# A change to a kernel

A Trainium2 kernel in raw Bass for eight cores. Each change is traced through the code before it is run; then its result is given, and at the end why.

## The inputs

From the reference program:

~~~python
D_MODEL = 2048
BATCH = 1
SEQ = 128
DEPTH = 1
DEC_BATCH = 1
DEC_SEQ = 512
PAST_LEN = 128
GRID_W = 64
D_A = 1024
H_B = 32
HEAD_DIM = 64
D_B = H_B * HEAD_DIM
LORA_W = 96
LORA_A = 96
LORA_G = 256
N_DIR = 2
PEER_HEADS = 8
N_KEYS = 128
N_EXPERTS = N_KEYS * N_KEYS
D_KEY = 256
HALF_KEY = D_KEY // 2
PEER_TOPK = 16
TOKEN_BLOCK = 128
RMS_EPS = 1e-6
GN_EPS = 64e-5
IN_WIDTHS = (D_A, D_A, D_A, D_B, D_B, D_B, LORA_W, LORA_W, LORA_A, LORA_A, LORA_G, D_MODEL, D_MODEL)
D_IN = 3 * D_A + 3 * D_B + 2 * LORA_W + 2 * LORA_A + LORA_G + 2 * D_MODEL
kernel_name = "hybrid_conv_rwkv7_peer_prefix_dit"
_drawn_inputs = setup_inputs
def setup_inputs(seed: int = 0) -> dict:
    key = jax.random.key(seed)
    ks = iter(jax.random.split(key, 32))
    nrm = lambda shape, s: jax.random.normal(next(ks), shape, jnp.float32) * s
    L = DEPTH
    return {
        "x_prompt": nrm((BATCH, SEQ, D_MODEL), 1.0),
        "x_sample": nrm((DEC_BATCH, DEC_SEQ, D_MODEL), 1.0),
        "state_rwkv": nrm((DEC_BATCH, L, N_DIR, H_B, HEAD_DIM, HEAD_DIM), 0.5),
        "c": nrm((DEC_BATCH, D_MODEL), 1.0),
        "c_ctx": nrm((D_MODEL,), 1.0),
        "w_ada": nrm((L, D_MODEL, 6 * D_MODEL), 0.5 * D_MODEL ** -0.5),
        "b_ada": nrm((L, 6 * D_MODEL), 0.01),
        "norm1_g": 1.0 + nrm((L, D_MODEL), 0.1),
        "norm2_g": 1.0 + nrm((L, D_MODEL), 0.1),
        "w_in": nrm((L, D_MODEL, D_IN), D_MODEL ** -0.5),
        "conv_w": nrm((L, 3, D_A), 0.5),
        "w_out_a": nrm((L, D_A, D_MODEL), D_A ** -0.5),
        "w0": nrm((L, N_DIR, D_B), 1.0),
        "w_up": nrm((L, N_DIR, LORA_W, D_B), 0.5 * LORA_W ** -0.5),
        "a0": nrm((L, N_DIR, D_B), 0.1),
        "a_up": nrm((L, N_DIR, LORA_A, D_B), 0.5 * LORA_A ** -0.5),
        "g_up": nrm((L, LORA_G, D_B), LORA_G ** -0.5),
        "k_k": 0.85 + nrm((L, D_B), 0.05),
        "k_a": 1.0 + nrm((L, D_B), 0.05),
        "r_k": nrm((L, H_B, HEAD_DIM), 0.1),
        "ln_g": 1.0 + nrm((L, D_B), 0.1),
        "ln_b": nrm((L, D_B), 0.01),
        "w_o": nrm((L, D_B, D_MODEL), D_B ** -0.5),
        "w_mix": nrm((L, D_MODEL, D_MODEL), D_MODEL ** -0.5),
        "w_q": nrm((L, D_MODEL, PEER_HEADS * D_KEY), D_MODEL ** -0.5),
        "sub_keys": nrm((L, 2, PEER_HEADS, N_KEYS, HALF_KEY), HALF_KEY ** -0.5),
        "u_tab": nrm((L, N_EXPERTS, D_MODEL), D_MODEL ** -0.5),
        "v_tab": nrm((L, N_EXPERTS, D_MODEL), 0.5),
        "final_g": 1.0 + nrm((D_MODEL,), 0.1),
    }
def setup_inputs(seed=0):
    import zlib
    import numpy as np
    out = dict(_drawn_inputs(seed))
    spreads = {}
    factors = {'state_rwkv': 8.0, 'b_ada': 2.871, 'k_k': 26.677, 'ln_g': 4.888, 'ln_b': 47.477}
    for name, (base, spread) in spreads.items():
        noise = np.random.default_rng([zlib.crc32(name.encode()), seed]).standard_normal(out[name].shape)
        drawn = base * np.exp(spread * noise) if base else spread * noise
        out[name] = __import__('jax').numpy.asarray(drawn.astype(out[name].dtype))
    for name, factor in factors.items():
        out[name] = (out[name] * factor).astype(out[name].dtype)
    return out
~~~

## The kernel

This version passes the check below. Parts that the changes do not touch are left out, as marked.

~~~python
from contextlib import ExitStack
import numpy as np
import concourse.bass as bass
from concourse import mybir
F32 = mybir.dt.float32
F32R = mybir.dt.float32r
U32 = mybir.dt.uint32
ALU = mybir.AluOpType
ACT = mybir.ActivationFunctionType
AX = mybir.AxisListType
P = 128
N_CORES = 8
# ... lines 13 to 20 left out
HEAD = 64
# ... lines 22 to 51 left out
UNITS = 2 * PAIRS
# ... lines 53 to 56 left out
class WeightStream:
# ... lines 58 to 66 left out
    def load(self, sync, r, slot):
        if r:
            sync.wait_ge(self.lo_done, 2 * r + slot - 1)
        sync.dma_start(self.raw[:, slot, :], self.dram[2 * r + slot]).then_inc(self.loaded[slot], 16)
    def split_hi(self, act, r, slot):
        act.wait_ge(self.loaded[slot], 16 * r + 16)
        if r:
            act.wait_ge(self.used, 2 * r + slot - 1)
        act.activation(self.hi[:, slot, :], self.raw[:, slot, :], ACT.Copy).then_inc(self.hi_done, 1)
    def split_lo(self, dve, r, slot):
        dve.wait_ge(self.hi_done, 2 * r + slot + 1)
        dve.tensor_tensor(self.lo[:, slot, :], self.raw[:, slot, :], self.hi[:, slot, :].bitcast(F32),
                          ALU.subtract).then_inc(self.lo_done, 1)
    def products(self, pe, r, slot, out, x_hi, x_lo, columns):
        pe.wait_ge(self.lo_done, 2 * r + slot + 1)
        for k in range(UK):
            w_hi = self.hi[:, slot, k * P:(k + 1) * P]
            w_lo = self.lo[:, slot, k * P:(k + 1) * P]
            for n, (w, x) in enumerate(((w_hi, x_hi), (w_hi, x_lo), (w_lo, x_hi))):
                for bank, t0, t1 in columns:
                    last = pe.matmul(out[:, bank, 0:t1 - t0], w, x[:, slot * UK + k, t0:t1],
                                     start=(slot == 0 and k == 0 and n == 0),
                                     stop=(slot == 1 and k == UK - 1 and n == 2))
# ... lines 90 to 96 left out
def modulation(nc, io, mod, cond_rows):
# ... lines 98 to 102 left out
    with ExitStack() as ctx:
        sb = lambda name, *shape: ctx.enter_context(nc.sbuf_tensor("m_" + name, [P, *shape], F32))
        sem = lambda name: nc.alloc_semaphore("m_" + name)
# ... lines 106 to 133 left out
        def _(act):
# ... lines 135 to 137 left out
            for i in range(N):
# ... lines 139 to 141 left out
                act.activation(sums[:, i % 2, :], ps[:, i % 2, :], ACT.Copy).then_inc(copied, 1)
# ... lines 143 to 187 left out
def norm(nc, io, name, x, gain, scale, shift, out_hi, out_lo, x_dram):
    with ExitStack() as ctx:
        sb = lambda n, *shape: ctx.enter_context(nc.sbuf_tensor(name + n, [P, *shape], F32))
        sem = lambda n: nc.alloc_semaphore(name + n)
# ... lines 192 to 207 left out
        def _(act):
# ... lines 209 to 217 left out
            for k in range(KT):
                act.wait_ge(shifted, 2 * (k + 1))
                act.activation(out_hi[:, k, :], out[:, k % 2, :], ACT.Copy).then_inc(hi_done, 1)
# ... lines 221 to 256 left out
def in_scan_order(kind):
    bank, first, end = kind[-1]
    n = NT if kind is ALL_COLUMNS else end - first
# ... lines 260 to 263 left out
def project(nc, io, name, dram, tiles, x_hi, x_lo, late=None):
    with ExitStack() as ctx:
        sem = lambda n: nc.alloc_semaphore(name + n)
# ... lines 267 to 282 left out
        def _(sync):
            if late:
                sync.dma_start(bias[:], io["b_ada"]).then_inc(bias_loaded, 16)
            for r in range(N):
                for slot in range(2):
                    ws.load(sync, r, slot)
# ... lines 289 to 294 left out
        def _(pe):
            for r in range(N):
                if r >= 2:
                    pe.wait_ge(copied, r - 1)
                for slot in range(2):
                    ws.products(pe, r, slot, ps[:, r % 2], x_hi, x_lo, tiles[r][1])
        @block.scalar
        def _(act):
            for slot in range(2):
                ws.split_hi(act, 0, slot)
            for r in range(N):
                if r + 1 < N:
                    for slot in range(2):
                        ws.split_hi(act, r + 1, slot)
# ... lines 309 to 326 left out
        def _(dve):
            for slot in range(2):
                ws.split_lo(dve, 0, slot)
            for r in range(N):
                for slot in range(2):
                    if r + 1 < N:
                        ws.split_lo(dve, r + 1, slot)
                    m = 2 * r + slot
# ... lines 335 to 342 left out
TOK = 64
NS, NCH = 7, 13
CH_OWN_A, CH_FA, CH_FB, CH_BA, CH_BB, CH_OWN_B = range(7, 13)
STEPS_IN_CHAIN = 7
K_B, K_K, K_V, K_A, K_W = range(5)
SLOT_F, SLOT_B, SLOT_OWN = range(3)
DIRS_OF = ((0, 1), (0, 1), (0, 1), (0, 1), (0,), (1,), (0, 1))
W_STACKS = ((0, 1, 2, 3), (4, 5, 6))
BATCHES = ((0, 1, 2, 3), (4, 5, 6))
LEVELS_DONE = 5
PT_INDEX = {**{c: c for c in range(STEPS_IN_CHAIN)}, CH_FB: 7, CH_BB: 8}
Q_INDEX = {**{c: c for c in range(STEPS_IN_CHAIN)}, CH_FA: 7, CH_FB: 8, CH_BA: 9, CH_BB: 10}
WITH_READ = ((CH_OWN_A, 0), (CH_FB, 1), (CH_BB, 2), (CH_OWN_B, 3))
OUT_SLOT = {CH_FA: SLOT_F, CH_FB: SLOT_F, CH_BA: SLOT_B, CH_BB: SLOT_B, CH_OWN_A: SLOT_OWN, CH_OWN_B: SLOT_OWN}
PREP_PE = ("w0", "w1", "a0", "a1", "sq0", "sq1", "cum00", "cum01", "cum10", "cum11")
PREP_ACT = ("square0", "square1", "sg0", "sg1", "aa0", "aa1", "log0", "log1", "root0", "root1",
# ... lines 359 to 364 stand in the diff
    return tuple(c for c in (2 * s, 2 * s + 1) if c < NCH)
def rwkv(nc, io, s_stored):
    W = UNITS * HEAD
    with ExitStack() as ctx:
        def sb(name, *shape, dt=F32):
            return ctx.enter_context(nc.sbuf_tensor("r_" + name, [P, *shape], dt))
        sem = lambda name: nc.alloc_semaphore("r_" + name)
        masks, causal = sb("masks", LEVELS_DONE + 1, TOK), sb("causal", 2, TOK)
# ... lines 373 to 380 left out
        sg = sb("sg", NS, W)
# ... lines 382 to 384 left out
        tok = sb("tok", NS, 5, W)
        ka, m = sb("ka", NS, UNITS, TOK), sb("m", NS, UNITS, TOK)
        brkr = sb("brkr", 3, 2, 2, PAIRS, TOK)
# ... lines 388 to 390 left out
        read_t, o_tok, bonus = sb("read_t", 4, PAIRS, TOK), sb("o_tok", 3, W), sb("bonus", 3, W)
# ... lines 392 to 396 left out
        bank = ctx.enter_context(nc.psum_tensor("r_bank", [P, 6, 512], F32))
        aux = ctx.enter_context(nc.psum_tensor("r_aux", [P, 2, 512], F32))
        CHAIN_BANK, O_BANKS, SEL_BANK = aux[:, 0], (aux[:, 1], aux[:, 0]), aux[:, 1]
# ... lines 400 to 407 left out
        ro_out, read_in, o_in = sem("ro_out"), sem("read_in"), sem("o_in")
# ... lines 409 to 414 left out
        after = lambda names, i, name: len(names) * i + names.index(name) + 1
# ... lines 416 to 420 left out
        half = lambda f: slice(f * TOK, (f + 1) * TOK)
        cols = lambda c: slice(c * TOK, (c + 1) * TOK)
        out_cols = lambda c: slice((c - CH_OWN_A) * TOK, (c - CH_OWN_A + 1) * TOK)
        unit = lambda p, h: slice(p * P + h * HEAD, p * P + (h + 1) * HEAD)
        q_of = lambda p, h: 2 * h + p
        both = lambda t: t.rearrange("p (a n) -> p a n", a=2)
        PH = ((0, 0), (0, 1), (1, 0), (1, 1))
        HALF_V = NV // 2
        aux_low = aux[:, :, 0:HALF_V]
        LOW_PARTS = ((0, HALF_V, (0, 1)), (HALF_V, 512, (0, 1)), (512, 640, (0,)), (640, 768, (1,)), (768, NV, (0, 1)))
        aux_place = lambda t0, t1: aux[:, t0 // HALF_V, t0 % HALF_V:t0 % HALF_V + t1 - t0]
        pq_first = lambda s: 4 if s % 2 == 0 else 2
        pq_bank = lambda s, f: bank[:, pq_first(s) + f]
        pq_pair = lambda s: bank[:, pq_first(s):pq_first(s) + 2]
        batch_stacks = lambda b: slice(BATCHES[b][0], BATCHES[b][-1] + 1)
        def pair_of(level, product, b):
            n = (4 * (level - 1) + 2 * product + b) % 3
            return bank[:, 2 * n:2 * n + 2].rearrange("p a n -> p (a n)")
        def in_pair(level, product, b):
            n = len(BATCHES[b]) * W
            return pair_of(level, product, b)[:, 0:n]
        def decay_low_pe(pe, i, n):
# ... lines 443 to 450 left out
            for s in W_STACKS[n]:
                rows = stack_rows(s)
                place = aux[0:rows, s % 4 // 2, (s % 2) * W:(s % 2 + 1) * W].rearrange("p (a n) -> p a n", a=PAIRS)
                for d in DIRS_OF[s]:
                    last = pe.matmul(place, low[:, 0, d, s * P:s * P + rows], up[:, :, d, :],
# ... lines 456 to 464 left out
        def squares_pe(pe, i, p):
            wait_act(pe, i, f"square{p}")
            wait_act(pe, i, "log0" if p else "aa1")
            for a in range(2):
                last = pe.matmul(aux[:, a, 0:HALF_V], head_ones[:], root(p)[:, a * HALF_V:(a + 1) * HALF_V],
                                 start=True, stop=True)
            last.then_inc(prep_pe, 1)
        def cumulate_pe(pe, i, p, n):
            wait_act(pe, i, "log1" if (p, n) == (0, 0) else f"em{p}0" if n else "em01")
            for s in W_STACKS[n]:
                for c in chunks_of(s):
                    f = c % 2
                    last = pe.matmul(aux[:, f, (s % 4) * P:(s % 4 + 1) * P], sg[half(f), s, p * P:(p + 1) * P], lm[half(f), :],
                                     start=True, stop=True)
            last.then_inc(prep_pe, 1)
        PREP_STEPS = (lambda pe, i: decay_low_pe(pe, i, 0), lambda pe, i: decay_low_pe(pe, i, 1),
# ... lines 481 to 484 left out
        def turn_pe(pe, i, s):
# ... lines 486 to 493 left out
            for k, src in enumerate((b_t, k_t, kv, a_t)):
                if s == NS - 1 and k < K_V:
                    continue
                for p in range(PAIRS):
                    of = src[:, p, 1, s * P:s * P + rows] if k == K_V else src[:, p, s * P:s * P + rows]
                    last = pe.transpose(bank[0:rows, k // 2, (k % 2) * W + p * P:(k % 2) * W + (p + 1) * P], of, ident[:])
            last.then_inc(t_out, 1)
        def products_pe(pe, i, s):
            if s:
                pe.wait_ge(set_in, NS * i + s)
                pe.wait_ge(m_in, NS * i + s)
            elif i:
# ... lines 506 to 512 stand in the diff
                        f = c % 2
                        pe.matmul(bank[half(f), 2 + h, p * TOK:(p + 1) * TOK], k_t[half(h), p, cols(c)], a_t[half(h), p, cols(c)],
                                  start=True, stop=True)
            for n, left in enumerate((b_t, k_t)):
                for p in range(PAIRS):
                    for h in range(2):
                        for c in chunks_of(s):
                            if c in OUT_SLOT:
# ... lines 521 to 523 left out
            for p in range(PAIRS):
                for h in range(2):
                    for c in chunks_of(s):
# ... lines 527 to 529 left out
        def first_w_pe(pe, i, n):
# ... lines 531 to 536 left out
            for s in (2 * n, 2 * n + 1):
                if s < NS:
                    for p, h in PH:
                        for c in chunks_of(s):
                            f, at = c % 2, (s % 2) * W + unit(p, h).start
                            last = pe.matmul(bank[half(f), 4 + n % 2, at:at + HEAD], ka[half(f), s, q_of(p, h), :],
                                             tok[half(f), s, K_V, unit(p, h)], start=True, stop=True)
            last.then_inc(w_out, 1)
        def bonus_pe(pe, i):
            pe.wait_ge(w_in, 4 * i + 3)
            for p in range(PAIRS):
                for rows, slot, t0, n in ((slice(0, P), SLOT_F, TOK, P), (slice(0, P), SLOT_B, 3 * TOK, P),
                                          (half(1), SLOT_OWN, 0, TOK), (half(0), SLOT_OWN, 5 * TOK, TOK)):
                    at = slot * UNITS + 2 * p
# ... lines 551 to 553 left out
        def inverse_pe(pe, i, prep):
            for level in range(1, LEVELS_DONE + 1):
                for b, stacks in enumerate(BATCHES):
                    done = 2 * (level - 1) + b
                    pe.wait_ge(x_ready, 10 * i + done + 1)
                    pe.wait_ge(ml_done, 10 * i + done + 1)
                    if level == 1:
                        pe.wait_ge(tok_in if b == 0 else set_in, NS * (i + 1))
                    for s in stacks:
                        for q in range(UNITS):
                            for f in range(len(chunks_of(s))):
                                at = ((s % 4) * UNITS + q) * TOK
# ... lines 566 to 572 stand in the diff
                        pe.wait_ge(bonus_in, i + 1)
                        pe.wait_ge(w_in, 4 * (i + 1))
                    pe.wait_ge(mx_in, 10 * i + done + 1)
                    for s in stacks:
                        for q in range(UNITS):
                            for f in range(len(chunks_of(s))):
                                at = ((s % 4) * UNITS + q) * TOK
# ... lines 580 to 586 stand in the diff
                pe.wait_ge(xt_ready, 12 * i + 11 + b)
            if s < 2:
                pe.wait_ge(w_in, 4 * (i + 1))
            else:
                pe.wait_ge(g_in, NS * i + s - 1)
            for p, h in PH:
                for c in chunks_of(s):
                    f = c % 2
                    place = bank[half(f), s % 2, :].rearrange("p (k n) -> p k n", k=2)[:, :, unit(p, h)]
                    last = pe.matmul(place, xt[half(f), s, q_of(p, h), :], tok[half(f), s, K_A:K_W + 1, unit(p, h)],
                                     start=True, stop=True)
            last.then_inc(g_out, 1)
        def carry_pe(pe, i, s):
# ... lines 600 to 610 left out
            tk = lambda f, k, p, h: tok[half(f), s, k, unit(p, h)]
            for p in range(PAIRS):
                for x_, h_ in ((0, 0), (1, 1), (0, 1), (1, 0)):
                    for c in chunks_of(s):
                        if c % 2 == x_ and c in PT_INDEX:
                            last = pe.matmul(pq_bank(s, x_)[half(h_), p * HEAD:(p + 1) * HEAD], tk(x_, K_A, p, h_), tk(x_, K_B, p, h_),
                                             start=True, stop=True)
                for left, right in ((K_B, K_W), (K_K, K_V)):
                    for x_, h_ in ((0, 0), (1, 1), (0, 1), (1, 0)):
                        for c in chunks_of(s):
                            if c % 2 == x_ and c in Q_INDEX:
                                last = pe.matmul(pq_bank(s, x_)[half(h_), P + p * HEAD:P + (p + 1) * HEAD],
                                                 tk(x_, left, p, h_), tk(x_, right, p, h_), start=(left == K_B), stop=(left == K_K))
            if s < NS - 1:
                last.then_inc(pq_out, 1)
            for c, n in WITH_READ:
                if c // 2 == s:
                    f = c % 2
                    for p, h in PH:
# ... lines 630 to 647 stand in the diff
                    for p, h in PH:
                        pe.matmul(CHAIN_BANK[half(h), (1 + d) * P + p * HEAD:(1 + d) * P + (p + 1) * HEAD],
                                  pt[half(h), PT_INDEX[at + 1], p, :], qs[half(h), Q_INDEX[at], p, :], start=True, stop=True)
            else:
                pe.wait_ge(step_in, STEPS_IN_CHAIN * i + c)
            for p, h in PH:
                last = pe.matmul(CHAIN_BANK[half(h), p * HEAD:(p + 1) * HEAD], pt[half(h), c, p, :], s_hat[half(h), c % 2, p, :],
                                 start=True, stop=True)
            last.then_inc(step_out, 1)
        def outputs_pe(pe, i):
# ... lines 658 to 660 left out
            state = {CH_OWN_A: lambda h, p: s_a[half(h), p, :], CH_OWN_B: lambda h, p: s_hat[half(h), STEPS_IN_CHAIN % 2, p, :],
                     CH_FB: lambda h, p: qs[half(h), Q_INDEX[CH_FA], p, :], CH_BB: lambda h, p: qs[half(h), Q_INDEX[CH_BA], p, :]}
            for p in range(PAIRS):
                for c, n in WITH_READ:
                    for h in range(2):
                        at = OUT_SLOT[c] * P + p * HEAD
# ... lines 667 to 669 left out
        def select_pe(pe, i):
            pe.wait_ge(o_added, i + 1)
            for p in range(PAIRS):
                for s, src in enumerate((o_tok, bonus)):
                    of = src[:, :, p * P:(p + 1) * P]
                    t0 = (2 * p + s) * P
                    pe.matmul(SEL_BANK[:, t0:t0 + OWN_S], of[:, SLOT_OWN], sel_own[:], start=True, stop=True)
                    pe.matmul(SEL_BANK[:, t0 + OWN_S:t0 + NO], of[:, SLOT_F], sel_p[:, 0:OWN_P], start=True, stop=False)
                    last = pe.matmul(SEL_BANK[:, t0 + OWN_S:t0 + NO], of[:, SLOT_B], sel_p[:, OWN_P:], start=False, stop=True)
            last.then_inc(sel_out, 1)
        def prepare_act(act, k, i):
            if k == 0:
# ... lines 682 to 687 left out
                act.activation(sg[:, 0:4].rearrange("p s n -> p (s n)"), aux[:].rearrange("p a n -> p (a n)"), ACT.Sigmoid
                               ).then_inc(prep_act, 1)
            if k == 1:
                wait_pe(act, i, "w1")
                act.activation(sg[:, 4:6].rearrange("p s n -> p (s n)"), aux[:, 0], ACT.Sigmoid)
                act.activation(sg[0:TOK, 6], aux[0:TOK, 1, 0:W], ACT.Sigmoid).then_inc(prep_act, 1)
# ... lines 694 to 705 left out
            if k >= 6:
# ... lines 707 to 711 left out
                if n == 0:
                    act.activation(by_half(flat[:, 0:8]), aux[:].rearrange("p a (s t) -> p a s t", t=P), ACT.Exp, scale=DECAY_RATE)
                    act.activation(e_l[:, p, 0:TOK], aux[:, 1, 3 * P:3 * P + TOK], ACT.Exp, scale=-DECAY_RATE).then_inc(prep_act, 1)
                else:
                    four = aux[:, :, 0:2 * P].rearrange("p a (s t) -> p a s t", t=P)
                    act.activation(by_half(flat[:, 8:12]), four, ACT.Exp, scale=DECAY_RATE)
                    act.activation(flat[:, 12], aux[:, 0, 2 * P:3 * P], ACT.Exp, scale=DECAY_RATE)
                    act.activation(e_l[:, p, TOK:5 * TOK].rearrange("p (s a t) -> p a s t", a=2, t=TOK), four[:, :, :, 0:TOK],
                                   ACT.Exp, scale=-DECAY_RATE)
                    act.activation(e_l[:, p, 5 * TOK:], aux[:, 0, 2 * P:2 * P + TOK], ACT.Exp, scale=-DECAY_RATE).then_inc(prep_act, 1)
# ... lines 722 to 726 left out
        def turn_act(act, i, s):
            act.wait_ge(t_out, NS * i + s + 1)
            if s < NS - 1:
                act.activation(tok[:, s, K_B:K_W].rearrange("p k n -> p (k n)"), bank[:, 0:2].rearrange("p a n -> p (a n)"), ACT.Copy
                               ).then_inc(tok_in, 1)
            else:
                act.activation(tok[0:TOK, s, K_V:K_W].rearrange("p k n -> p (k n)"), bank[0:TOK, 1], ACT.Copy).then_inc(tok_in, 1)
            act.wait_ge(b_out, NS * i + s + 1)
            rows = slice(0, stack_rows(s))
            act.activation(m[rows, s].rearrange("p (h a) t -> p h (a t)", a=2), bank[rows, 4:6, 0:P], ACT.Copy).then_inc(m_in, 1)
        def first_w_act(act, i, n):
            act.wait_ge(w_out, 4 * i + n + 1)
            if n < 3:
                act.activation(tok[:, 2 * n:2 * n + 2, K_W, :], bank[:, 4 + n % 2].rearrange("p (s n) -> p s n", s=2), ACT.Copy
                               ).then_inc(w_in, 1)
            else:
                act.activation(tok[0:TOK, 6, K_W, :], bank[0:TOK, 5, 0:W], ACT.Copy).then_inc(w_in, 1)
        def inverse_act(act, i, prep):
            for level in range(1, LEVELS_DONE + 1):
                for b in range(2):
                    done = 2 * (level - 1) + b
                    act.wait_ge(mx_out, 10 * i + done + 1)
                    if level > 1:
# ... lines 750 to 764 stand in the diff
            if i >= 2:
                act.wait_ge(own_stored[i % 2], 16 * (i // 2))
            act.activation(picked[:, i % 2], SEL_BANK.rearrange("p (a s t) -> p a s t", a=PAIRS, s=2)[:, :, :, 0:NO],
                           ACT.Copy).then_inc(sel_in, 1)
        def prepare_dve(dve, k, i):
            step = lambda instruction: instruction.then_inc(prep_dve, 1)
            if k == 5:
                for p in range(PAIRS):
                    wait_act(dve, i, f"root{p}")
                    if i:
                        dve.wait_ge(b_out, NS * i)
                    step(dve.scalar_tensor_tensor(a_t[:, p], kv[:, p, 0, :], param(PAIRS * i + p, 0), root(p), ALU.mult, ALU.mult))
            if k in (7, 9):
                p = (k - 7) // 2
                chunks = lambda t: t.rearrange("p (c t) -> p c t", t=TOK)
                wait_act(dve, i, f"em{p}1")
                wait_pool(dve, i, f"aa_kk{p}")
                step(dve.tensor_tensor(chunks(a_t[:, p]), chunks(a_t[:, p]), em[:, p, :, 1, :], ALU.mult))
                step(dve.scalar_tensor_tensor(chunks(b_t[:, p]), chunks(b_t[:, p]), -1.0, em[:, p, :, 0, :], ALU.mult, ALU.mult))
                step(dve.tensor_tensor(r_t[:, i % 2, p], r_in[:, p], e_l[:, p], ALU.mult))
        def finish_prepare_dve(dve, i):
            step = lambda instruction: instruction.then_inc(prep_dve, 1)
            chunks = lambda t: t.rearrange("p (c t) -> p c t", t=TOK)
            for p in range(PAIRS):
                wait_pool(dve, i, f"kd{p}")
                step(dve.tensor_tensor(chunks(k_t[:, p]), chunks(aa[:, p]), em[:, p, :, 0, :], ALU.mult))
                step(dve.scalar_tensor_tensor(rkd[:, p], r_in[:, p], param(PAIRS * i + p, 3), aa[:, p, CH_OWN_A * TOK:],
                                              ALU.mult, ALU.mult))
            step(dve.reciprocal(e_h[:, i % 2], em[:, :, :, 0, TOK - 1]))
        def products_dve(dve, i, s):
# ... lines 795 to 797 left out
            outs = [c for c in chunks_of(s) if c in OUT_SLOT]
# ... lines 799 to 806 left out
            dve.tensor_tensor(brkr[at, OUT_SLOT[outs[-1]]].rearrange("p h k a t -> p h (k a) t"),
                              bank[at, 2:4, P:3 * P].rearrange("p h (k t) -> p h k t", t=TOK),
                              causal[at, 1, None, None, :].to_broadcast((n, 2, 2 * PAIRS, TOK)), ALU.mult).then_inc(set_in, 1)
        def bonus_dve(dve, i):
            dve.wait_ge(bonus_out, i + 1)
            for n, (rows, slots, src) in enumerate(((slice(0, P), slice(0, 2), tok[:, 4:6, K_V, :]),
                                                    (half(1), slice(2, 3), tok[half(1), 3:4, K_V, :]),
                                                    (half(0), slice(2, 3), tok[half(0), 6:7, K_V, :]))):
# ... lines 815 to 819 left out
        def first_inverse_dve(dve, i, b):
            stacks, at = BATCHES[b], batch_stacks(b)
            shape = (P, len(stacks), UNITS, TOK)
            dve.wait_ge(m_in, NS * i + stacks[-1] + 1)
            dve.tensor_tensor(xt[:, at], m[:, at], masks[:, 0, None, None, :].to_broadcast(shape), ALU.mult).then_inc(xt_part, 1)
            dve.wait_ge(xt_part, 2 * i + b + 1)
            dve.tensor_tensor(xt[:, at], xt[:, at], eye64[:, None, None, :].to_broadcast(shape), ALU.add).then_inc(xt_ready, 1)
            dve.wait_ge(xt_ready, 12 * i + b + 1)
            flat = lambda t: t[:, at].rearrange("p s q t -> p (s q t)")
# ... lines 829 to 835 stand in the diff
                    dve.wait_ge(add_out, 10 * i + done + 1)
                    dve.tensor_tensor(flat(xt), flat(xt), in_pair(level, 1, b), ALU.add).then_inc(xt_ready, 1)
# ... lines 838 to 844 stand in the diff
            by = lambda t: t.rearrange("p f (a v) -> p f a v", a=PAIRS)
            n, f = len(pts), pts[0] % 2
            dve.tensor_tensor(pt[:, PT_INDEX[pts[0]]:PT_INDEX[pts[0]] + n], by(pq_pair(s)[:, f:f + n, 0:P]),
                              eye64[:, None, None, :].to_broadcast((P, n, PAIRS, HEAD)), ALU.add).then_inc(pt_in, 1)
            n = len(q_s)
            if s == 0:
                dve.wait_ge(coef, 9 * i + 8)
            scale = c_q[:, :, q_s[0]:q_s[0] + n].rearrange("p a c -> p c a")[:, :, :, None]
            dve.tensor_tensor(qs[:, Q_INDEX[q_s[0]]:Q_INDEX[q_s[0]] + n], by(pq_pair(s)[:, 0:n, P:2 * P]),
                              scale.to_broadcast((P, n, PAIRS, HEAD)), ALU.mult).then_inc(q_in, 1)
        def finish_carry_dve(dve, i):
            for p in range(PAIRS):
                if p == 0:
# ... lines 858 to 864 stand in the diff
            dve.tensor_tensor(read_t[:, 3], pq_bank(NS - 1, 0)[:, 0:P].rearrange("p (a t) -> p a t", a=PAIRS),
                              r_of[:, 2, :, 1, :], ALU.add).then_inc(read_in, 1)
        def chain_dve(dve, i, c):
            now, to = CHAIN_BANK[:, 0:P].rearrange("p (a v) -> p a v", a=PAIRS), (c + 1) % 2
            dve.wait_ge(step_out, STEPS_IN_CHAIN * i + c + 1)
            if c % 2:
                for p in range(PAIRS):
                    last = dve.scalar_tensor_tensor(s_hat[:, to, p, :], now[:, p], hop[:, p, c:c + 1], qs[:, c, p, :], ALU.mult, ALU.add)
# ... lines 873 to 890 left out
            for p in range(PAIRS):
                if n:
                    last = dve.scalar_tensor_tensor(s_a[:, p, :], z[:, p, :], c_a[:, p, n:n + 1], s_a[:, p, :], ALU.mult, ALU.add)
                else:
                    last = dve.tensor_scalar(s_a[:, p, :], z[:, p, :], c_a[:, p, 0:1], None, ALU.mult)
            last.then_inc(s_a_done, 1)
            if c == 0:
                dve.wait_ge(final_part, i + 1)
                dve.tensor_tensor(s_out[:], s_out[:], qs[:, Q_INDEX[CH_FB]:Q_INDEX[CH_BB] + 1:2], ALU.add).then_inc(s_final, 1)
        def outputs_dve(dve, i):
            dve.wait_ge(o_out, i + 1)
            by_pair = lambda t: t.rearrange("p o (a h v) -> p o a h v", a=PAIRS, h=2)
            place = lambda h, rows: O_BANKS[h][rows, 0:3 * P].rearrange("p (o a v) -> p o a v", o=3, a=PAIRS)
            for h in range(2):
                out = by_pair(o_tok[half(1)])[:, :, :, h, :]
                dve.tensor_tensor(out, out, place(h, half(1)), ALU.add)
                out = by_pair(o_tok[half(0)])[:, SLOT_OWN, :, h, :]
                last = dve.tensor_tensor(out, out, place(h, half(0))[:, SLOT_OWN], ALU.add)
            last.then_inc(o_added, 1)
        def inverse_pool(pool, i, prep):
            for level in range(1, LEVELS_DONE + 1):
                for b, stacks in enumerate(BATCHES):
                    if level == 1:
                        pool.wait_ge(m_in, NS * i + stacks[-1] + 1)
                    else:
                        pool.wait_ge(mx_out, 10 * i + 2 * (level - 2) + b + 1)
                    n = len(stacks)
                    pool.tensor_tensor(m_l[:, b, 0:n], m[:, batch_stacks(b)],
                                       masks[:, level, None, None, :].to_broadcast((P, n, UNITS, TOK)), ALU.mult).then_inc(ml_done, 1)
                if level == 2:
                    coefficients_pool(pool, i)
                if level in (4, 5):
                    prep(level - 4)
        def coefficients_pool(pool, i):
# ... lines 925 to 938 left out
            step(pool.tensor_tensor(hop[:, :, 6:7], h[:, :, 6:7], h[:, :, CH_OWN_B:CH_OWN_B + 1], ALU.mult))
            pool.tensor_tensor(c_a[:], c_a[:], h[:, :, CH_OWN_A:CH_OWN_A + 1].to_broadcast((P, PAIRS, 4)), ALU.mult)
            step(pool.tensor_tensor(c_b[:, :, 3:4], h[:, :, CH_OWN_B:CH_OWN_B + 1], over(ends[:, 3:4], 1), ALU.mult))
# ... lines 942 to 960 left out
        def _(pe):
            pe.wait_ge(const_loaded, 16 * CONSTS)
            pe.wait_ge(ready, READY)
            for step in PREP_STEPS:
                step(pe, 0)
            for s in range(NS):
                turn_pe(pe, 0, s)
                products_pe(pe, 0, s)
            for n in range(4):
                first_w_pe(pe, 0, n)
# ... lines 971 to 977 stand in the diff
                    carry_pe(pe, i, s - 1)
                carry_pe(pe, i, NS - 1)
                for s in range(NS):
                    chain_pe(pe, i, s)
                    if more:
                        turn_pe(pe, i + 1, s)
                        products_pe(pe, i + 1, s)
                outputs_pe(pe, i)
                if more:
# ... lines 987 to 989 left out
                if more:
                    bonus_pe(pe, i + 1)
        @block.scalar
        def _(act):
            act.wait_ge(const_loaded, 16 * CONSTS)
            act.wait_ge(ready, READY)
            for k in range(len(PREP_STEPS)):
                prepare_act(act, k, 0)
            for s in range(NS):
                turn_act(act, 0, s)
            for n in range(4):
# ... lines 1001 to 1007 stand in the diff
                        turn_act(act, i + 1, s)
                    for n in range(4):
                        first_w_act(act, i + 1, n)
                select_act(act, i)
        @block.vector
        def _(dve):
            dve.wait_ge(const_loaded, 16 * CONSTS)
            dirs, lora = b_t[:], em[:].rearrange("p a c m t -> p (a c m t)").rearrange("p (n t) -> p n t", n=4)
# ... lines 1016 to 1026 left out
            dve.tensor_scalar(lm[:, TOK:], causal[:, 0], -1.0, 0.5, ALU.mult, ALU.add).then_inc(ready, 1)
            dve.wait_ge(ready, READY)
            for k in range(len(PREP_STEPS)):
                prepare_dve(dve, k, 0)
            finish_prepare_dve(dve, 0)
            for s in range(NS):
                products_dve(dve, 0, s)
            for b in range(2):
                first_inverse_dve(dve, 0, b)
# ... lines 1036 to 1042 stand in the diff
                        dve.wait_ge(bonus_out, i + 1)
                        finish_prepare_dve(dve, i + 1)
                finish_carry_dve(dve, i)
                for s in range(NS):
# ... lines 1047 to 1057 stand in the diff
        def _(pool):
            pool.wait_ge(const_loaded, 16 * CONSTS)
            pool.wait_ge(ready, READY)
            for k in range(2):
                prepare_pool(pool, k, 0)
            for i in range(N_GROUPS):
                inverse_pool(pool, i, lambda k: prepare_pool(pool, k, i + 1) if i + 1 < N_GROUPS else None)
        @block.sync
# ... lines 1066 to 1120 left out
def finish_rwkv(nc, io, gd, y):
    PIECES = ((0, 6), (6, 12), (12, 16))
    with ExitStack() as ctx:
        sb = lambda s, *shape: ctx.enter_context(nc.sbuf_tensor("f_" + s, [P, *shape], F32))
        sem = lambda s: nc.alloc_semaphore("f_" + s)
# ... lines 1126 to 1212 left out
def norm_own(nc, io, name, x, n, groups, gain, scale, shift, out, x_dram=None, out_dram=None, stored=None, ws=None):
    QUARTERS, KQ = 4, KT // 4
    with ExitStack() as ctx:
        sb = lambda s, *shape: ctx.enter_context(nc.sbuf_tensor(name + s, [P, *shape], F32))
        sem = lambda s: nc.alloc_semaphore(name + s)
# ... lines 1218 to 1284 left out
def conv_own(nc, io, ws, h, z_out):
    with ExitStack() as ctx:
        sb = lambda s, *shape: ctx.enter_context(nc.sbuf_tensor("a_" + s, [P, *shape], F32))
        sem = lambda s: nc.alloc_semaphore("a_" + s)
# ... lines 1289 to 1325 left out
        def _(act):
            for j in range(ZT):
# ... lines 1328 to 1330 left out
                act.activation(c[:, j % 2, 0:width(j)], ps[:, j % 2, 0, 0:width(j)], ACT.Copy).then_inc(c_copied, 1)
# ... lines 1332 to 1352 left out
def gates_own(nc, io, ws, h, z, gated_a, gate_b, gd):
    UNITS = 5
    with ExitStack() as ctx:
        sem = lambda s: nc.alloc_semaphore("g_" + s)
# ... lines 1357 to 1398 left out
def merge_own(nc, io, ws, y, gated_a, gate_b, merged):
    with ExitStack() as ctx:
        sem = lambda s: nc.alloc_semaphore("mg_" + s)
# ... lines 1402 to 1424 left out
def mix_own(nc, io, ws, merged, gate1, x1):
    with ExitStack() as ctx:
        sem = lambda s: nc.alloc_semaphore("mx_" + s)
# ... lines 1428 to 1449 left out
def top_experts(nc, io, ws, h2, picks):
# ... lines 1451 to 1453 left out
    with ExitStack() as ctx:
        tok = lambda n, *shape, dt=F32: ctx.enter_context(nc.sbuf_tensor("t_" + n, [NO, *shape], dt))
        sem = lambda n: nc.alloc_semaphore("t_" + n)
# ... lines 1457 to 1459 left out
        iota, scores, rest = tok("iota", TOPK), tok("scores", 2, NB, N_KEYS), tok("rest", NB, N_KEYS)
        val, idx, idx_f = tok("val", 2, NB, TOPK), tok("idx", 2, NB, TOPK, dt=U32), tok("idx_f", 2, NB, TOPK)
        cand, cand_rest = tok("cand", NB, TOPK * TOPK), tok("cand_rest", NB, TOPK * TOPK)
        top, pos = tok("top", NB, TOPK), tok("pos", NB, TOPK, dt=U32)
        ab, ab_f = tok("ab", 2, NB, TOPK, dt=U32), tok("ab_f", 2, NB, TOPK)
        chosen = tok("chosen", 2, NB * TOPK, TOPK)
        carrier = tok("carrier", TOPK)
        res, total = tok("res", 3, NB, TOPK), tok("total", NB)
# ... lines 1468 to 1502 left out
        def _(act):
            for r in range(2 * H):
# ... lines 1505 to 1508 left out
                act.activation(q[:, half, :], q_ps[:, half, 0:NO], ACT.Copy).then_inc(q_copied, 1)
# ... lines 1510 to 1512 left out
                act.activation(scores[:, half, 0], s_ps[0:NO, half, 0:N_KEYS], ACT.Copy).then_inc(s_copied, 1)
# ... lines 1514 to 1594 left out
def experts_own(nc, io, h2, picks, x1, gate2):
    SLOTS = 4
    HALF_D = D // 2
    with ExitStack() as ctx:
        sb = lambda s, *shape, dt=F32: ctx.enter_context(nc.sbuf_tensor("e_" + s, [P, *shape], dt))
        sem = lambda s: nc.alloc_semaphore("e_" + s)
# ... lines 1601 to 1610 left out
        h_ps = ctx.enter_context(nc.psum_tensor("e_h_ps", [P, 2, HALF_D], F32))
# ... lines 1612 to 1639 left out
        def _(pe):
# ... lines 1641 to 1648 left out
            def spread_h(t):
                pe.wait_ge(one_ready, t + 1)
                for half in range(2):
# ... lines 1652 to 1655 left out
                    for c in range(2):
                        col = slice(half * HALF_D + c * 512, half * HALF_D + (c + 1) * 512)
                        place = h_ps[:, half, c * 512:(c + 1) * 512]
                        pe.matmul(place, pick_one[:, t % 2, :], h_hi[:, col], start=True, stop=False)
                        last = pe.matmul(place, pick_one[:, t % 2, :], h_lo[:, col], start=False, stop=True)
# ... lines 1661 to 1686 left out
        def _(act):
            act.wait_ge(turned, 1)
            act.activation(weights[:], o_ps[:, 1, 0:NO], ACT.Copy).then_inc(weights_ready, 1)
            act.wait_ge(h_turned, 1)
            for half in range(2):
                act.activation(h_hi[:, half * HALF_D:(half + 1) * HALF_D], h_ps[:, half, :], ACT.Copy).then_inc(hi_done, 1)
# ... lines 1693 to 1697 left out
            for c in range(4):
                act.activation(out_rows[:, c * 512:(c + 1) * 512], o_ps[0:NO, c, :], ACT.Copy).then_inc(out_copied, 1)
# ... lines 1700 to 1747 left out
def program(nc, io):
    y_stored, state_stored = nc.alloc_semaphore("y_stored"), nc.alloc_semaphore("state_stored")
    with ExitStack() as outer:
# ... lines 1751 to 1754 left out
        with ExitStack() as ctx:
# ... lines 1756 to 1759 left out
            with nc.sbuf_tensor("x_in", [P, KT, NT], F32) as x:
                phase(norm, nc, io, "n1_", x, io["norm1_g"], scale1, shift1, h_hi, h_lo, x_dram=io["x"])
            phase(project, nc, io, "lr", io["w_lora"],
                  [(io["lora"][n], ALL_COLUMNS, (ACT.Tanh, ACT.Copy)[n // 2]) for n in range(4)], h_hi, h_lo)
            phase(project, nc, io, "kvr", io["w_kvr"],
                  [(io["kv"][n], ALL_COLUMNS, ACT.Copy) for n in range(2 * NJ)]
                  + [(io["r"][n], OUT_COLUMNS, ACT.Copy) for n in range(NJ)], h_hi, h_lo, late=(mod, cond_rows))
# ... lines 1767 to 1771 left out
        with nc.sbuf_tensor("h_own", [P, KT, NE], F32) as h_own, nc.sbuf_tensor("z_own", [P, ZT, WIDE], F32) as z_own:
            with nc.sbuf_tensor("x_ext", [P, KT, NE], F32) as x_ext:
# ... lines 1774 to 1777 left out
        with nc.sbuf_tensor("y_own", [P, KT, WIDE], F32) as y_own, nc.sbuf_tensor("merged", [P, KT, WIDE], F32) as merged:
# ... lines 1779 to 1781 left out
        with (nc.sbuf_tensor("h2", [P, KT, WIDE], F32) as h2,
              nc.sbuf_tensor("picks", [NO, 3, PEER_HEADS, TOPK], F32) as picks):
# ... lines 1784 to 1786 left out
        with nc.sbuf_tensor("y_out", [P, KT, NO], F32) as y_out:
# ... lines 1788 to 1802 left out
    before, after = max(p - 1, 0), min(p + OWN_P, T_PROMPT - 1)
# ... lines 1804 to 1806 left out
    first, last = float(core > 0), float(core < N_CORES - 1)
# ... lines 1808 to 1826 left out
def layout(x_prompt, x_sample, state_rwkv, c, c_ctx, w_ada, b_ada, norm1_g, norm2_g, w_in, conv_w,
# ... lines 1828 to 1854 left out
    level = lambda l: (i[:, None] >> (l + 1) == i >> (l + 1)) & (i[:, None] >> l & 1 == 0) & (i >> l & 1 == 1)
    f["r_masks"] = np.stack([level(l) for l in range(LEVELS)], 1).astype(np.float32)
# ... lines 1857 to 1873 left out
def kernel(**inputs):
# ... lines 1875 to 1880 left out
    io = {n: nc.dram_tensor("in_" + n, a.shape, mybir.dt.from_np(a.dtype), kind="ExternalInput").ap()
          for n, a in {**shared, **own[0]}.items()}
    for n, shape in SCRATCH.items():
        io[n] = nc.dram_tensor("s_" + n, shape, F32, kind="Internal").ap()
    for n, shape in OUTPUTS.items():
        io[n] = nc.dram_tensor("out_" + n, shape, F32, kind="ExternalOutput").ap()
# ... lines 1887 to 1894 left out
~~~

## The check

Each version is built for the chip and then run in the instruction-level simulator with its race detector on. The run must end, and the outputs must be finite and agree with the reference within bounds. A version can fail by a data race, a semaphore race, a deadlock, NaN or inf, wrong values, a read of memory that it has not written, or a refusal by the build. The simulator fills memory that was never written with NaN and refuses most reads of bytes that still belong to an earlier tile.

## Change 1, to the kernel above

~~~diff
--- before.py
+++ after.py
@@ -359,6 +359,7 @@
             "em00", "em01", "em10", "em11", "rate0", "rate1")
 PREP_DVE = ("kk0", "kk1", "a_t0", "b_t0", "r_t0", "a_t1", "b_t1", "r_t1", "k_t0", "rkd0", "k_t1", "rkd1", "e_h")
 PREP_POOL = ("aa_kk0", "aa_kk1", "kd0", "kd1")
+PREP_AT = {0: 0, 2: 1, 4: 2, 6: 3, 8: 4, 9: 5, 11: 6, 12: 7, 13: 8, 15: 9}
 def stack_rows(s):
     return P if s < NS - 1 else TOK
 def chunks_of(s):
@@ -506,7 +507,7 @@
                 pe.wait_ge(q_in, 6 * i)
                 pe.wait_ge(pt_in, 6 * i)
                 pe.wait_ge(read_in, i)
-                pe.wait_ge(o_in, i)
+                pe.wait_ge(o_in, 2 * i)
             for p in range(PAIRS):
                 for h in range(2):
                     for c in chunks_of(s):
@@ -566,7 +567,7 @@
                                 last = pe.matmul(pair_of(level, 0, b)[half(f), at:at + TOK], m_l[half(f), b, s % 4, q, :],
                                                  x[half(f), s, q, :], start=True, stop=True)
                     last.then_inc(mx_out, 1)
-                prep(2 * (level - 1))
+                    prep(4 * (level - 1) + b)
                 for b, stacks in enumerate(BATCHES):
                     done = 2 * (level - 1) + b
                     if level == 1 and b == 0:
@@ -580,7 +581,7 @@
                                 last = pe.matmul(pair_of(level, 1, b)[half(f), at:at + TOK], t_sb[half(f), s, q, :], xt[half(f), s, q, :],
                                                  start=True, stop=True)
                     last.then_inc(add_out, 1)
-                prep(2 * (level - 1) + 1)
+                    prep(4 * (level - 1) + 2 + b)
         def solve_pe(pe, i, s):
             b = s // 4
             if s in (0, 4):
@@ -630,18 +631,20 @@
                         place = (aux[half(h), 1, n * P + p * TOK:n * P + (p + 1) * TOK] if f else
                                  pq_bank(s, 0)[half(h), p * TOK:(p + 1) * TOK])
                         last = pe.matmul(place, tk(f, K_A, p, h), brkr[half(f), OUT_SLOT[c], h, 0, p, :], start=True, stop=True)
-            for c in chunks_of(s) if s in (4, 5) else (CH_OWN_A, CH_OWN_B) if s == NS - 1 else ():
-                f, slot = c % 2, OUT_SLOT[c]
-                for p, h in PH:
-                    place = (aux[half(f), 0, slot * W:(slot + 1) * W] if slot != SLOT_OWN else pq_bank(s, 1)[half(f), 0:W])[:, unit(p, h)]
-                    pe.matmul(place, brkr[half(f), slot, h, 0, p, :], tok[half(f), c // 2, K_W, unit(p, h)], start=True, stop=False)
-                    last = pe.matmul(place, brkr[half(f), slot, h, 1, p, :], tok[half(f), c // 2, K_V, unit(p, h)], start=False, stop=True)
-            if s == NS - 1:
+            pair = chunks_of(s) if s in (4, 5) else (CH_OWN_B, CH_OWN_A) if s == NS - 1 else ()
+            for p, h in PH if pair else ():
+                for n, kind in ((0, K_W), (1, K_V)):
+                    for c in pair:
+                        f, slot = c % 2, OUT_SLOT[c]
+                        place = (aux[half(f), 0, slot * W:(slot + 1) * W] if slot != SLOT_OWN else pq_bank(s, 1)[half(f), 0:W])[:, unit(p, h)]
+                        last = pe.matmul(place, brkr[half(f), slot, h, n, p, :], tok[half(f), c // 2, kind, unit(p, h)],
+                                         start=(n == 0), stop=(n == 1))
+            if s >= 5:
                 last.then_inc(ro_out, 1)
         def chain_pe(pe, i, c):
             if c == 0:
                 pe.wait_ge(s_first, i + 1)
-                pe.wait_ge(o_in, i + 1)
+                pe.wait_ge(o_in, 2 * i + 1)
                 pe.wait_ge(pt_in, 6 * (i + 1))
                 pe.wait_ge(q_in, 6 * (i + 1))
                 for d, at in enumerate((CH_FA, CH_BA)):
@@ -750,15 +753,17 @@
                         act.wait_ge(add_out, 10 * i + done - 1)
                     act.activation(t_sb[:, batch_stacks(b)].rearrange("p s q t -> p (s q t)"), in_pair(level, 0, b), ACT.Copy
                                    ).then_inc(mx_in, 1)
-                prep(2 * (level - 1))
-                prep(2 * (level - 1) + 1)
+                    prep(4 * (level - 1) + b)
+                for b in range(2):
+                    prep(4 * (level - 1) + 2 + b)
         def solve_act(act, i):
             for s in range(NS):
                 rows = slice(0, stack_rows(s))
                 act.wait_ge(g_out, NS * i + s + 1)
                 act.activation(tok[rows, s, K_A:K_W + 1].rearrange("p k n -> p (k n)"), bank[rows, s % 2], ACT.Copy).then_inc(g_in, 1)
-            act.wait_ge(ro_out, i + 1)
-            act.activation(o_tok[:, SLOT_F:SLOT_OWN].rearrange("p o n -> p (o n)"), aux[:, 0], ACT.Copy)
+            act.wait_ge(ro_out, 2 * i + 1)
+            act.activation(o_tok[:, SLOT_F:SLOT_OWN].rearrange("p o n -> p (o n)"), aux[:, 0], ACT.Copy).then_inc(o_in, 1)
+            act.wait_ge(ro_out, 2 * i + 2)
             act.activation(o_tok[:, SLOT_OWN], pq_bank(NS - 1, 1)[:, 0:W], ACT.Copy).then_inc(o_in, 1)
         def select_act(act, i):
             act.wait_ge(sel_out, i + 1)
@@ -829,7 +834,8 @@
             dve.transpose(flat(x), flat(xt)).then_inc(x_ready, 1)
         def inverse_dve(dve, i, prep):
             for level in range(1, LEVELS_DONE + 1):
-                prep(2 * (level - 1))
+                for b in range(2):
+                    prep(4 * (level - 1) + b)
                 for b in range(2):
                     done, at = 2 * (level - 1) + b, batch_stacks(b)
                     flat = lambda t: t[:, at].rearrange("p s q t -> p (s q t)")
@@ -838,7 +844,7 @@
                     if level < LEVELS_DONE:
                         dve.wait_ge(xt_ready, 12 * i + 2 + done + 1)
                         dve.transpose(flat(x), flat(xt)).then_inc(x_ready, 1)
-                prep(2 * (level - 1) + 1)
+                    prep(4 * (level - 1) + 2 + b)
         def carry_dve(dve, i, s):
             dve.wait_ge(pq_out, 6 * i + s + 1)
             pts, q_s = [c for c in chunks_of(s) if c in PT_INDEX], [c for c in chunks_of(s) if c in Q_INDEX]
@@ -858,7 +864,7 @@
                     dve.wait_ge(st_loaded[i % 2], 16 * PAIRS * (i // 2 + 1))
                 last = dve.tensor_scalar(s_hat[:, 0, p, :], st[:, i % 2, p, 0, :], e_h[:, i % 2, p, 0:1], None, ALU.mult)
             last.then_inc(s_first, 1)
-            dve.wait_ge(ro_out, i + 1)
+            dve.wait_ge(ro_out, 2 * i + 2)
             r_of = r_t[:, i % 2].rearrange("p a (n m t) -> p n a m t", m=2, t=TOK)
             dve.tensor_tensor(read_t[:, 0:3], aux[:, 1, 0:3 * P].rearrange("p (n a t) -> p n a t", a=PAIRS, t=TOK),
                               r_of[:, :, :, 0, :], ALU.add)
@@ -971,7 +977,7 @@
             bonus_pe(pe, 0)
             for i in range(N_GROUPS):
                 more = i + 1 < N_GROUPS
-                inverse_pe(pe, i, lambda k: PREP_STEPS[k](pe, i + 1) if more else None)
+                inverse_pe(pe, i, lambda n: PREP_STEPS[PREP_AT[n]](pe, i + 1) if more and n in PREP_AT else None)
                 solve_pe(pe, i, 0)
                 for s in range(1, NS):
                     solve_pe(pe, i, s)
@@ -1001,7 +1007,7 @@
                 first_w_act(act, 0, n)
             for i in range(N_GROUPS):
                 more = i + 1 < N_GROUPS
-                inverse_act(act, i, lambda k: prepare_act(act, k, i + 1) if more else None)
+                inverse_act(act, i, lambda n: prepare_act(act, PREP_AT[n], i + 1) if more and n in PREP_AT else None)
                 solve_act(act, i)
                 if more:
                     for s in range(NS):
@@ -1036,7 +1042,7 @@
             bonus_dve(dve, 0)
             for i in range(N_GROUPS):
                 more = i + 1 < N_GROUPS
-                inverse_dve(dve, i, lambda k: prepare_dve(dve, k, i + 1) if more else None)
+                inverse_dve(dve, i, lambda n: prepare_dve(dve, PREP_AT[n], i + 1) if more and n in PREP_AT else None)
                 for s in range(NS - 1):
                     carry_dve(dve, i, s)
                     if s == 2 and more:
@@ -1047,11 +1053,9 @@
                     chain_dve(dve, i, s)
                     if more:
                         products_dve(dve, i + 1, s)
-                        if s == 4:
-                            first_inverse_dve(dve, i + 1, 0)
                 outputs_dve(dve, i)
-                if more:
-                    first_inverse_dve(dve, i + 1, 1)
+                for b in range(2) if more else ():
+                    first_inverse_dve(dve, i + 1, b)
                 if more:
                     bonus_dve(dve, i + 1)
         @block.gpsimd
~~~

### Trace

1. Hunks in diff order.
 - `PREP_AT` is new: it maps twenty prep points (0..19) to steps 0..9.
 - `products_pe`, s=0: `o_in` threshold becomes `2 * i`.
 - `inverse_pe`: prep is called after each batch, n = 4(level-1)+b and +2+b.
 - `carry_pe`: the read-out products are reordered (aux bank 0, `pq_bank(s, 1)`). `ro_out` is incremented at s=5 and s=6.
 - `chain_pe`, c=0: waits `o_in` at `2 * i + 1`.
 - `inverse_act`: prep after each batch.
 - `solve_act`: two waits on `ro_out` and two increments of `o_in`, one per copy into `o_tok`.
 - `inverse_dve`: prep at the new points.
 - `finish_carry_dve`: `ro_out` at `2 * i + 2`.
 - The three callers index through `PREP_AT`.
 - DVE: `first_inverse_dve(i + 1, 0)` moves from s=4 to after `outputs_dve`.

2. Prep coverage. The keys 0,2,4,6,8,9,11,12,13,15 give steps 0..9 once each and in order. All keys fall in levels 1 to 4, and `n in PREP_AT` skips the rest. PE, ACT and DVE each visit n in ascending order, so no step is lost or swapped.

3. Can the new prep points deadlock? At n=8, PE issues sq0 after `wait_act(..."aa1")`, which ACT made at n=6. At n=9, sq1 waits "log0", and ACT reaches n=8 after copying batch 0 of level 3, for which PE has already sent `mx_out`. At n=11, cum00 waits "log1", from ACT at n=9. At n=12, cum01 waits "em00", from ACT at n=11. At n=13, cum10 waits "em01", from n=12. At n=15, cum11 waits "em10", from n=13. DVE at n=12 stands ahead of its level 4 additions and waits "em01" and "aa_kk0". Level 4 first products need `x_ready` from DVE level 3, already issued, and `ml_done` from Pool, which needs only level 3's `mx_out`. Pool calls `prep(0)` after that. At n=15 DVE waits for "aa_kk1", which comes at the latest from Pool's level 5, and that needs only level 4's `mx_out`. The body of `prepare_pool` is left out. On the printed names no cycle forms.

4. Does step 0 now run too early? It used to follow batch 1's `set_in` wait and now follows batch 0's product. PE's own products and turns of group i precede it in the code. The DVE products also precede both `first_inverse_dve` calls, so `x_ready` for batch 0 already comes after them. The inverse uses `bank`, while prep uses `aux`. The waits at the head of `decay_low_pe` are left out and unaltered. ACT's k=6 at n=11 comes after level 3's `mx_out`, hence after Pool's level 3 `ml_done`, which Pool issues after `coefficients_pool`. Nothing printed is overtaken.

5. Moved `first_inverse_dve`. It writes `xt` and `x` later than before, so the reads by `solve_pe` of group i are further behind it. PE needs `x_ready` only in `inverse_pe(i + 1)`, after `outputs_pe(i)`. The `xt_part` count 2i+b+1 and the `xt_ready` count 12i+b+1 keep their order b=0, b=1. `outputs_dve` does not depend on either, so the move is harmless.

6. Accumulation in the reordered `carry_pe`. At s=6 the order is c=12 (f=0) start, c=7 (f=1) start, c=12 stop, c=7 stop, for each p, h. Two groups are open at once in one bank. Does the second start clear the first? The Trainium skill's PSUM page says the zero region is the bank times the quadrants the matmul writes. f=0 writes partitions 0-63 and f=1 writes 64-127, which are disjoint quadrants. The next (p, h) begins after both stops and uses other columns, with data kept. At s=4 and s=5 the pairs are (8,9) and (10,11), even and odd, so the same holds. The sums are right.

7. `ro_out` counts. In group i the increments are 2i+1 at s=5 and 2i+2 at s=6. ACT reads `aux[:, 0]` at 2i+1, when slots F (s=4) and B (s=5) are complete, since matmuls end in program order. Carry 6 writes banks 4 and 5 (`pq_first(6)` = 4), so PE and ACT do not meet in one bank. ACT then reads bank 5 after 2i+2, and DVE reads `aux[:, 1]` and bank 4 after 2i+2. All different banks.

8. `o_in` against PSUM reuse. `chain_pe` c=0 writes `CHAIN_BANK` = `aux[:, 0]`. Its wait at 2i+1 covers ACT's first copy, the only one reading that bank. Bank 5 is next written by `products_pe(i + 1, s)` and later steps, and `pe.wait_ge(o_in, 2 * i)` with i+1 in place of i means 2i+2: both copies done. The PSUM side closes.

9. `o_in` against the SBUF side. The same semaphore also ordered `o_tok`. Who orders ACT's second copy, `act.activation(o_tok[:, SLOT_OWN], pq_bank(NS - 1, 1)[:, 0:W], ACT.Copy)`, before `outputs_dve`? DVE there waits only `dve.wait_ge(o_out, i + 1)`, then executes `dve.tensor_tensor(out, out, place(h, half(1)), ALU.add)` over all three slots of `by_pair(o_tok[half(1)])`, and the `SLOT_OWN` line on the other half. Both read and rewrite `o_tok[:, SLOT_OWN]`. The order therefore has to come through PE, from ACT's `o_in` to `o_out`.
 - Before the change: PE waited `o_in` at i+1 in `chain_pe` c=0, and the single increment sat on the second copy. PE's `o_out` came later. Ordered.
 - After, i=0 with more: chain 0 waits 1 (first copy), then `products_pe(1, 0)` waits 2 before `outputs_pe(0)`. Ordered, by way of the next group's products.
 - After, middle group i: `products_pe(i + 1, 0)` waits 2i+2. Ordered.
 - After, last group L = N_GROUPS-1: `more` is false, so `turn_pe` and `products_pe` are skipped. PE has waited only for 2L+1, the first copy. The value 2L+2 is waited for by no printed line.

10. Is there another path in the last group? `finish_carry_dve` waits `ro_out` 2L+2, which shows PE's products are done, not ACT's copy. ACT's next act is `select_act`, which waits `sel_out`, itself behind `o_added`: too late to help. The waits heading `outputs_pe` and part of `chain_dve` are left out. They are unaltered, while the scale of `o_in` doubled, so an old threshold of i+1 there would not demand 2L+2. The seven chain steps make the copy finish sooner in time, but no increment carries that to DVE. The overview page of the Trainium skill states that engines synchronise only through semaphores, and that unsynchronised access to the same memory is a real hazard.

11. Remaining consumers. `select_pe` reads `o_tok` after `o_added` and inherits the same gap. The operands of the new matmuls and copies are the same tensors and engines as before, so no refusal shows.

12. Weighing. Deadlock, sums, PSUM banks and counts hold on the printed lines. The one fault is ACT's write of `o_tok[:, SLOT_OWN]` against DVE's read and write in `outputs_dve` of the last group, ordered by nothing printed, on every schedule. Values would probably come out right, but the race detector should report the unordered pair. The forecast is a data race, with the doubt resting on unseen waits.

Verdict before the run: it fails with a data race (chance of passing: 14 in 100).

### Result

The version failed with a data race.

~~~text
RaceCondition: Single-core race (core 0)
READ(r_o_tok) without proper synchronization with prior op WRITE(r_o_tok) which is Activation instruction #853, but this READ is only synchronized with Activation instructions through #852.
Prior Instruction I-17831 : ACT Activation wait:S[r_ro_out]>=16 out=[dt.float32@r_o_tok_set+512:[[768, 128], [1, 256]]] in=[dt.float32@r_bank_set+2560:[[3072, 128], [1, 256]], 0, 1, 0] func=ActivationFunctionType.Copy  update:S[r_o_in]++1
Current Instruction I-19195 : DVE TensorTensor wait:S[r_o_out]>=8 out=[dt.float32@r_o_tok_set+49152:[[768, 64], [128, 6], [1, 64]]] in=[dt.float32@r_o_tok_set+49152:[[768, 64], [128, 6], [1, 64]], dt.float32@r_aux_set+66048:[[1024, 64], [1, 384]]] op=AluOpType.add 
~~~

## Trying a fix

Step 9 found it: I-17831 is the SLOT_OWN copy of the last group, i = 7 (`ro_out` 16 = 2i+2), and I-19195 the first addition in `outputs_dve` (`o_out` 8). Only #852, the first copy, is ordered. DVE needs `o_in` at 2i+2; waiting there leaves the chain's early start.

~~~diff
--- before.py
+++ after.py
@@ -905,4 +905,5 @@
                 dve.tensor_tensor(s_out[:], s_out[:], qs[:, Q_INDEX[CH_FB]:Q_INDEX[CH_BB] + 1:2], ALU.add).then_inc(s_final, 1)
         def outputs_dve(dve, i):
+            dve.wait_ge(o_in, 2 * i + 2)
             dve.wait_ge(o_out, i + 1)
             by_pair = lambda t: t.rearrange("p o (a h v) -> p o a h v", a=PAIRS, h=2)
~~~

The new wait counts both copies, so every group's additions and later `select_pe` reads follow them. ACT's copies depend on PE's `carry_pe`, not on `outputs_dve(i)`, so no cycle forms. A later `o_in` increment comes from the same ACT queue, after the counted ones, so the count does not race. The first race stood in the last group's outputs, leaving little code in which another could hide; unseen later phases are unchanged. Chance of passing: 94 in 100.

The patched version passed the check.

The run confirms that ordering DVE's additions after both copies closes the race; the patched version was not run on a chip. The wait cures the fault and keeps the split of `o_in` and PE's start of the chain after the first copy. In groups before the last it repeats an order that PE's waits already gave. PE could instead wait ahead of `outputs_pe` in the last group, which would hold its products too.

## Why change 1 failed

The rule, from the overview page of the Trainium skill: engines are ordered only by semaphores. Before the change, `chain_pe` waited for the group's single `o_in`, on the second copy, and `o_out` carried that order to DVE. On a chip the pair is unordered: DVE could add to stale bytes and ACT overwrite the sum. That needs ACT to lag the whole chain, so harm is possible but improbable (not run).

The trace in hindsight. The forecast was right, for the right cause. Step 9 decided it: PE "has waited only for 2L+1, the first copy". Step 1 miscounts: `PREP_AT` has ten keys, so it maps ten of the twenty prep points, as step 2 then uses it.

Step 10 rested partly on left-out waits at the head of `outputs_pe` and in `chain_dve`. The message closes that doubt, since nothing there ordered the second copy. Step 3 left the body of `prepare_pool` open, and step 4 the head of `decay_low_pe`; the patched version keeps the prep order and passes, so the simulator found no deadlock or race there. Step 12's "Values would probably come out right" remains a guess, not run.

To carry over. When one semaphore increment is split in two and a wait is relaxed to the first, list every buffer the old wait ordered, SBUF as well as PSUM, and trace the last loop trip, where the next trip's waits are absent.
